# A change to a kernel

A Trainium2 kernel in Tile. Each change is traced through the code before it is run; then its result is given, and at the end why.

## The inputs

From the reference program:

~~~python
D_MODEL = 1024
BATCH = 1
SEQ = 512
DEPTH = 1
HEAD_DIM = 64
MIX_WIDTH = D_MODEL
ATTN_WIDTH = MIX_WIDTH // 2
ATTN_Q_HEADS = ATTN_WIDTH // HEAD_DIM
ATTN_KV_HEADS = 2
KV_WIDTH = ATTN_KV_HEADS * HEAD_DIM
WINDOW = 128
ATTN_BLOCK = 128
RWKV_WIDTH = MIX_WIDTH // 4
RWKV_HEADS = RWKV_WIDTH // HEAD_DIM
DECAY_LORA = 64
ICLR_LORA = 64
RWKV_LN_EPS = 64e-5
GLA_VAL_WIDTH = MIX_WIDTH // 4
GLA_HEADS = 4
GLA_VAL_DIM = GLA_VAL_WIDTH // GLA_HEADS
GLA_KEY_WIDTH = GLA_VAL_WIDTH // 2
GLA_KEY_DIM = GLA_KEY_WIDTH // GLA_HEADS
GLA_GATE_LORA = 16
GLA_GATE_NORMALIZER = 16.0
GLA_CHUNK = 64
IN_SPLITS = (ATTN_WIDTH, KV_WIDTH, KV_WIDTH, ATTN_WIDTH,
             3 * RWKV_WIDTH, RWKV_WIDTH,
             GLA_KEY_WIDTH, GLA_KEY_WIDTH, GLA_VAL_WIDTH, GLA_VAL_WIDTH)
IN_WIDTH = 2 * ATTN_WIDTH + 2 * KV_WIDTH + 4 * RWKV_WIDTH + 2 * GLA_KEY_WIDTH + 2 * GLA_VAL_WIDTH
NORM_EPS = 1e-6
DEPTH_2 = 2
N_META = 16
BLOCK_Q = 128
ROPE_THETA = 10000.0
RMS_EPS = 1e-6
def setup_inputs(seed=0):
    out = dict(first_inputs(seed))
    for name, value in second_inputs(seed + 1).items():
        if name != "x":
            out[name + "_2"] = value
    return out
def setup_inputs(seed=0):
    import zlib
    import numpy as np
    out = dict(_drawn_inputs(seed))
    spreads = {}
    factors = {'attn_sinks': 4.357,
     'rwkv_mu_w': 8.0,
     'rwkv_a0': 4.001,
     'rwkv_k_k': 5.165,
     'rwkv_k_a': 2.887,
     'rwkv_ln_w': 3.394,
     'rwkv_ln_b': 4.687,
     'gla_gk_b': 3.448,
     'gla_norm_w': 3.373,
     'da_lambda_q1_2': 8.0,
     'da_subln_2': 3.265,
     'dsa_norm_2': 4.327,
     'dsa_idx_k_norm_2': 5.623,
     'ffn_norm_2': 2.877,
     'ffn_conv_b_2': 2.923}
    for name, (base, spread) in spreads.items():
        noise = np.random.default_rng([zlib.crc32(name.encode()), seed]).standard_normal(out[name].shape)
        drawn = base * np.exp(spread * noise) if base else spread * noise
        out[name] = __import__('jax').numpy.asarray(drawn.astype(out[name].dtype))
    for name, factor in factors.items():
        out[name] = (out[name] * factor).astype(out[name].dtype)
    return out
~~~

## The kernel

This version passes the check below. Parts that the changes do not touch are left out, as marked.

~~~python
import math
from contextlib import ExitStack
import numpy as np
import concourse.bass as bass
import concourse.tile as tile
from concourse import mybir
F32 = mybir.dt.float32
F32R = mybir.dt.float32r
BF16 = mybir.dt.bfloat16
AF = mybir.ActivationFunctionType
OP = mybir.AluOpType
AX = mybir.AxisListType
PSUM = bass.MemoryType.PSUM
P = 128
D = 1024
KT = 8
L = 512
NM = 16
T = L + NM
TH = T // 2
F = 2816
FT = F // P
NEG = -1.0e30
QT = [(0, 16, 16)] + [(16 + P * i, P, 16 + P * (i + 1)) for i in range(4)]
TB = [(P * i, min(P, T - P * i)) for i in range(5)]
VECS = [("ada_b", 24), ("norm_pre", 8), ("norm_post", 8), ("mu_rkv", 6), ("mu_w", 8), ("mu_a", 8),
        ("w0", 2), ("a0", 2), ("k_k", 2), ("k_a", 2), ("r_k", 2), ("ln_w", 2), ("ln_b", 2), ("gk_b", 1),
        ("gla_w", 1), ("da_norm", 8), ("subln", 1), ("dsa_norm", 8), ("idx_norm", 1), ("ffn_norm", 16),
        ("final", 8)]
VOFF = {}
# ... lines 31 to 34 left out
NV = _o
FIRST = (2, 0, 4, 3, 1, 5)
class Kern:
    def __init__(self, tc, I, out, dbg=None):
        self.tc, self.nc, self.I, self.out, self.dbg = tc, tc.nc, I, out, dbg or {}
        self.n = 0
    def tap(self, name, t):
        if name in self.dbg:
            self.nc.sync.dma_start(self.dbg[name], t)
    def nm(self, s):
        self.n += 1
        return f"{s}_{self.n}"
    def t(self, tag, shape, dtype=F32, bufs=None, pool=None):
        pool = pool or self.tp
        kw = {"bufs": bufs} if bufs is not None else {}
        return pool.tile(list(shape), dtype, name=self.nm(tag), tag=tag, **kw)
    def vec(self, name, i, rows=slice(0, P)):
        o = VOFF[name] + i
        return self.vecs[rows, o:o + 1]
    def wraw(self):
        return self.t("wraw", [P, KT, P], bufs=3)
    def wload(self, src, m, k0=0, kt=KT, cols=P, to=None):
        w = to if to is not None else self.wraw()
        self.nc.sync.dma_start(w[:, :kt, :cols], src[m, :, k0:k0 + kt, :cols])
        return w[:, :kt, :cols]
    def wsplit(self, w, m=P, kt=KT, eng=None, own=False):
        hi, lo = (self.r4([P, KT, P], F32R) if own else
                  self.t(n, [P, KT, P], F32R, bufs=2) for n in ("whi", "wlo"))
        self.nc.scalar.copy(hi[:, :kt, :m], w)
        (eng or self.nc.vector).tensor_tensor(lo[:, :kt, :m], w, hi[:, :kt, :m].bitcast(F32), op=OP.subtract)
        return hi, lo
    def mm3(self, ps, w, x, m=P, halves=((0, TH), (TH, TH)), start=True, stop=True, kt=KT, ks=None):
        nc = self.nc
        whi, wlo = w
        for k in ks or range(kt):
            xh, xl = x[k]
            for j, (a, b) in enumerate(((whi, xh), (whi, xl), (wlo, xh))):
                for h, (o, n) in enumerate(halves):
                    nc.tensor.matmul(ps[:m, h, :n], a[:, k, :m], b[:, o:o + n],
                                     start=start and k == 0 and j == 0,
                                     stop=stop and k == kt - 1 and j == 2)
    def mmtile(self):
        return self.t("mm", [P, 2, 512], pool=self.ps, bufs=2)
    def attile(self):
        return self.t("at", [P, 2, 512], pool=self.ps, bufs=2)
    def split(self, src, hi, lo):
        self.nc.scalar.copy(hi, src)
        self.nc.vector.tensor_tensor(lo, src, hi.bitcast(F32), op=OP.subtract)
    def token_sums(self, sq, tb=TB):
        ps = self.attile()
        for i, (o, n) in enumerate(tb):
            self.nc.tensor.matmul(ps[:n, 0, i:i + 1], sq[:, o:o + n], self.ones[:sq.shape[0], 0:1], start=True, stop=True)
        return ps
    def rsqrt_tok(self, ps, n, scale, eps):
        nc = self.nc
        ms = self.t("small", [P, 8], bufs=6)
        nc.gpsimd.memset(ms, 1.0)
        if self.tail:
            nc.vector.tensor_scalar(ms[:, :n - 1], ps[:, 0, :n - 1], scale, eps, op0=OP.mult, op1=OP.add)
            nc.vector.tensor_scalar(ms[:16, n - 1:n], ps[:16, 0, n - 1:n], scale, eps, op0=OP.mult, op1=OP.add)
        else:
            nc.vector.tensor_scalar(ms[:, :n], ps[:, 0, :n], scale, eps, op0=OP.mult, op1=OP.add)
        rs = self.t("small", [P, 8], bufs=6)
        nc.gpsimd.tensor_tensor(rs[:, :n], ms[:, :n], self.mhalf[:, :n], op=OP.pow)
        return rs
    def bcast_tok(self, rs, tb=TB):
        ps = self.attile()
        nc = self.nc
        for i, (o, n) in enumerate(tb):
            for h in range(2):
                a, b = max(o, h * TH), min(o + n, (h + 1) * TH)
                if a < b:
                    nc.tensor.matmul(ps[:, h, a - h * TH:b - h * TH], rs[:n, i:i + 1].to_broadcast([n, P]),
                                     self.ident[:n, a - o:b - o], start=True, stop=True)
        return ps
    def gained(self, t, name, i):
        g = self.vec(name, i)
        hi, lo = self.htile(), self.htile()
        self.nc.scalar.activation(hi, t, AF.Copy, scale=g)
        self.nc.vector.scalar_tensor_tensor(lo, t, g, hi.bitcast(F32), op0=OP.mult, op1=OP.subtract)
        return hi, lo
    def entry(self, x, name=None, off=0, parts=None):
        nc = self.nc
        made, acc, rs = parts is not None, [], []
        parts = parts or []
        def tile(k):
            if name and not made:
                parts.append(self.gained(x[k], name, off + k))
            if not acc:
                acc.append(self.t("acc", [P, T], bufs=1, pool=self.sp))
                nc.scalar.activation(acc[0], x[k], AF.Square)
            else:
                sq = self.tmp()
                nc.scalar.activation(sq, x[k], AF.Square)
                (nc.gpsimd if made and k % 2 else nc.vector).tensor_tensor(acc[0], acc[0], sq, op=OP.add)
        def scale():
            if not rs:
                ps = self.rsqrt_sums(acc[0], 1.0 / D, 1e-6)
                rs.append(self.t("rsb", [P, T], bufs=1, pool=self.sp))
                nc.scalar.copy(self.v2(rs[0]), ps[:, :, :TH])
                if self.cos:
                    nc.vector.tensor_tensor(self.cos, self.cos, rs[0], op=OP.mult)
                    nc.vector.tensor_tensor(self.sin, self.sin, rs[0], op=OP.mult)
            return rs[0]
        return tile, lambda: (parts, scale)
    def htile(self):
        return self.t("h", [P, T], F32R, bufs=16)
    def rsqrt_sums(self, sq, scale, eps):
        self.tail = True
        return self.bcast_tok(self.rsqrt_tok(self.token_sums(sq), 5, scale, eps))
    @staticmethod
    def v2(ap):
        return ap.rearrange("p (a b) -> p a b", a=2)
    def r2(self, n=L):
        return self.t("r2", [P, 516], bufs=self.r2_bufs, pool=self.bp)[:, :n]
    def r4(self, shape, dtype=F32):
        return self.t("r4", shape, dtype, bufs=self.r4_bufs, pool=self.bp)
    def b2(self, n=L):
        return self.t("b2", [P, L], bufs=self.b2_bufs, pool=self.bp)[:, :n]
    def s2(self, n=L):
        return self.t("s2", [P, L], bufs=self.s2_bufs, pool=self.bp)[:, :n]
    def ar(self):
        return self.t("ar", [P, 1088], bufs=2, pool=self.bp)
    def pj(self):
        return self.t("pj", [P, L], bufs=2, pool=self.ps)
    def rp(self):
        return self.t("rp", [P, L], bufs=3, pool=self.ps)
    def gb(self):
        return self.t("gb", [P, L], bufs=1, pool=self.ps)
    def sb(self):
        return self.t("sb", [P, L], bufs=2, pool=self.ps)
    def proj1(self, m):
        ps = self.pj()
        self.mm3(ps[:, None, :], self.wsplit(self.wload(self.I["w_in"], m)), self.h1, halves=((0, L),))
        return ps
    def rsqrt1(self, sq, scale, eps, n, psum, guard=False):
        nc = self.nc
        sq = sq if isinstance(sq, list) else [sq]
        rhs = self.ones[:, 0:1] if n == 1 else self.blk2
        ps = psum()[:, :4 * n].rearrange("p (a b) -> p a b", b=n)
        last = len(sq) - 1
        for j, t in enumerate(sq):
            for i in range(4):
                nc.tensor.matmul(ps[:, i], t[:, i * P:(i + 1) * P], rhs, start=j == i == 0, stop=j == last and i == 3)
        r = self.t("sm1", [P, 4, 2], bufs=4, pool=self.bp)[:, :, :n]
        if guard:
            nc.vector.tensor_scalar(r, ps, eps, None, op0=OP.max)
        else:
            nc.scalar.activation(r, ps, AF.Copy, scale=scale, bias=eps)
        nc.gpsimd.tensor_tensor(r, r, self.mhalf[:, :4 * n].rearrange("p (a b) -> p a b", b=n), op=OP.pow)
        ps = psum()
        m = P // n
        for j in range(n):
            for i in range(4):
                nc.tensor.matmul(ps[j * m:(j + 1) * m, i * P:(i + 1) * P],
                                 r[:, i, j:j + 1].to_broadcast([P, m]), self.ident, start=True, stop=True)
        return ps
    def gate2(self, m, tag="gt", bufs=4):
        ps = self.proj1(m)
        g = self.t(tag, [P, L], bufs=bufs, pool=self.bp)
        self.nc.scalar.activation(g, ps, AF.Tanh, scale=0.5)
        self.nc.vector.scalar_tensor_tensor(g, g, 1.0, ps, op0=OP.add, op1=OP.mult)
        return g
    def ada(self, m, cact):
        w = self.wraw().rearrange("p a b -> p (a b)")
        self.nc.sync.dma_start(w, self.I["ada_wT"][m])
        col = self.t("ada", [P, 1], bufs=2, pool=self.bp)
        self.nc.vector.scalar_tensor_tensor(w, w, 1.0, cact, op0=OP.mult, op1=OP.mult, accum_out=col)
        return col
    def prepare(self, x):
        nc, I = self.nc, self.I
        V = nc.vector
        sc = lambda n, w: self.t(n, [P, w], bufs=1, pool=self.bp)
        cact, th = self.r4([P, D]), self.ar()[:, :D]
        nc.scalar.dma_start(cact, I["c"].to_broadcast([P, D]))
        nc.scalar.activation(th, cact, AF.Tanh, scale=0.5)
        V.scalar_tensor_tensor(cact, th, 1.0, cact, op0=OP.add, op1=OP.mult)
        V.tensor_scalar(cact, cact, 0.5, None, op0=OP.mult)
        xs = [t[:, NM:] for t in x]
        acc = self.b2()
        for k in range(KT):
            sq = self.b2() if k else acc
            nc.scalar.activation(sq, xs[k], AF.Square)
            if k:
                V.tensor_tensor(acc, acc, sq, op=OP.add)
        scale, shift, self.gate = sc("scale", 8), sc("shift", 8), sc("gate", 8)
        b1 = sc("b1", 8)
        V.tensor_scalar(b1, self.vecs[:, VOFF["ada_b"] + 8:VOFF["ada_b"] + 16], 1.0, None, op0=OP.add)
        self.h1, self.first = [], []
        rsb = self.b2()
        nc.scalar.copy(rsb, self.rsqrt1(acc, 1.0 / D, 1e-6, 1, self.sb))
        for k in range(KT + 1):
            if k < KT:
                s, b = scale[:, k:k + 1], shift[:, k:k + 1]
                V.tensor_scalar(s, self.ada(8 + k, cact), b1[:, k:k + 1], self.vec("norm_pre", k), op0=OP.add,
                                op1=OP.mult)
                V.tensor_scalar(b, self.ada(k, cact), self.vec("ada_b", k), None, op0=OP.add)
                (nc.gpsimd if k % 2 else V).tensor_tensor(xs[k], xs[k], rsb, op=OP.mult)
                nc.scalar.activation(xs[k], xs[k], AF.Identity, scale=s, bias=b)
            if k < 6:
                to = self.ar()[:, :D].rearrange("p (a b) -> p a b", a=KT) if k < 4 else None
                w = self.wload(I["w_in"], FIRST[k], to=to)
                self.first.append(self.wsplit(w, own=k < 4, eng=nc.gpsimd if k < 4 else V))
            if k:
                hi, lo = self.htile(), self.htile()
                self.split(xs[k - 1], hi[:, :L], lo[:, :L])
                self.h1.append((hi, lo))
        self.cact = cact
    def gates(self):
        for k in range(KT):
            self.nc.vector.tensor_scalar(self.gate[:, k:k + 1], self.ada(16 + k, self.cact), self.vec("ada_b", 16 + k),
                                         self.vec("norm_post", k), op0=OP.add, op1=OP.mult)
    def rwkv(self, out):
        nc, I = self.nc, self.I
        A, V = nc.scalar.activation, nc.vector
        c0 = math.exp(-0.5)
        col = lambda n, w: self.t(n, [P, w], bufs=1, pool=self.bp)
        half = col("half", 4)
        V.tensor_scalar(half[:, 0:2], self.vecs[:, VOFF["w0"]:VOFF["w0"] + 2], 0.5, None, op0=OP.mult)
# ... lines 254 to 257 left out
        pss = [self.rp(), self.rp(), self.rp(), self.pj(), self.pj(), self.sb()]
        for k in range(KT):
            for ps, w in zip(pss, self.first):
                self.mm3(ps[:, None, :], w, self.h1, halves=((0, L),), ks=(k,))
        for m, ps in zip(FIRST, pss):
            zt = self.r2(1 + L)
            nc.gpsimd.memset(zt[:, 0:1], 0.0)
            nc.scalar.copy(zt[:, 1:], ps)
            if m < 4:
                d = self.r2()
            else:
                d = self.t("vz", [P, 64 + L], bufs=2, pool=self.bp)
                nc.gpsimd.memset(d[:, :64], 0.0)
                d = d[:, 64:]
            V.tensor_tensor(d, zt[:, 0:L], zt[:, 1:], op=OP.subtract)
            V.scalar_tensor_tensor(d, d, self.vec("mu_rkv", m), zt[:, 1:], op0=OP.mult, op1=OP.add)
            z[m] = d
        raw = self.wload(I["lora"], 0)
        mu = self.wraw()
        for j, n in enumerate(("mu_w", "mu_a")):
            m = self.vecs[:, VOFF[n]:VOFF[n] + 8]
            nc.gpsimd.tensor_tensor(mu[:, :, 64 * j:64 * j + 64], raw[:, :, 64 * j:64 * j + 64],
                            m[:, :, None].to_broadcast([P, KT, 64]), op=OP.mult)
        nc.gpsimd.tensor_tensor(raw, raw, mu, op=OP.subtract)
        pl = [self.pj(), self.pj()]
        for ps, w in zip(pl, (raw, mu)):
            self.mm3(ps[:, None, :], self.wsplit(w, eng=nc.gpsimd), self.h1, halves=((0, L),))
        lora = self.r2()
        nc.scalar.copy(lora, pl[0])
# ... lines 287 to 292 left out
        nc.scalar.dma_start(self.gk2, I["gk2"])
        gate = [self.gate2(m) for m in (6, 7)]
        self.gates()
        yield
        bonus, AR, BK, G = [], [], [], []
        GM = {}
        for hp in range(2):
# ... lines 300 to 310 left out
            V.tensor_tensor_scan(cs, self.rmask, sg, 0.0, op0=OP.mult, op1=OP.add)
            V.tensor_tensor(cm, cs, sg, op=OP.subtract)
            A(cm, cm, AF.Exp, scale=-c0)
            eL, emL = sg, self.r2()
            A(eL, cs, AF.Exp, scale=-c0)
            A(emL, cs, AF.Exp, scale=c0)
            g8 = self.t("g8", [P, 8], bufs=2, pool=self.bp)
            V.tensor_copy(g8, eL[:, 63::64])
            G.append(g8)
            sq = cs
            A(sq, k, AF.Square, scale=self.vec("k_k", hp))
# ... lines 322 to 360 left out
        md = self.dp.tile([4, 64, 8, 64], F32, name="md", tag="md")
# ... lines 362 to 370 left out
        X16, tmp = xd[:, 0], Db[:, 1]
# ... lines 372 to 378 left out
        xdd = self.dp.tile([P, 2, 16, 16], F32, name="xdd", tag="xdd")
# ... lines 380 to 383 left out
        X, XT = half8(), half8()
# ... lines 385 to 430 left out
        def small(f, hh):
            v = eight()
            for c in range(8):
                for hp in range(2):
                    lhsT, rhs = f(hp, c)
                    nc.tensor.matmul(v[hps[hp], c], lhsT, rhs, start=True, stop=True)
            return v
# ... lines 438 to 451 left out
        lo, hi = [slice(64 * hp, 64 * hp + 32) for hp in range(2)], [slice(64 * hp + 32, 64 * hp + 64) for hp in range(2)]
# ... lines 453 to 480 left out
        S = self.r4([P, 8, 2, 64])
# ... lines 482 to 528 left out
    def gla(self, out):
        nc, I = self.nc, self.I
        A, V = nc.scalar.activation, nc.vector
        ps = self.pj()
# ... lines 533 to 536 left out
        A(q, self.proj1(8), AF.Copy, scale=32 ** -0.5)
# ... lines 538 to 544 left out
        A(az, az, AF.Exp, scale=-1.0)
# ... lines 546 to 551 left out
        A(eg, az, AF.Exp, scale=-i16)
        A(eb, nb, AF.Exp, scale=-i16)
# ... lines 554 to 559 left out
        def tokens(t, dst):
            ps = self.gb()
            for i in range(4):
                nc.tensor.transpose(ps[:, i * P:(i + 1) * P], t[:, i * P:(i + 1) * P], self.ident)
            nc.scalar.copy(dst, ps.rearrange("p (a b) -> p a b", a=4))
        tk = self.dp.tile([4, P, 3, P], F32, name="tk", tag="tk")
# ... lines 566 to 578 left out
        A(ke, ke, AF.Exp, scale=i16)
        V.tensor_tensor(ke, k, ke, op=OP.mult)
        lev = []
        for n in (32, 16):
            t = self.b2()
            t3, nb3 = (a.rearrange("p (c t) -> p c t", t=2 * n) for a in (t, nb))
            C = L // (2 * n)
# ... lines 586 to 603 left out
        kb, gb, qb = blk
# ... lines 605 to 616 left out
        ad = self.dp.tile([P, 256], F32, name="ad", tag="ad")
        nc.sync.dma_start(ad, Ab)
        yield
        AT = [self.b2().rearrange("p (h a t) -> p h a t", h=2, a=4) for _ in range(2)]
# ... lines 621 to 645 left out
        S = self.b2().rearrange("p (c t) -> p c t", c=8)
# ... lines 647 to 657 left out
        for hp in range(2):
# ... lines 659 to 674 left out
            sq = self.b2()
            A(sq, y, AF.Square)
            rs = self.rsqrt1(sq, 1.0 / 64, 1e-5, 2, self.gb)
            V.scalar_tensor_tensor(y, y, self.vec("gla_w", 0), rs, op0=OP.mult, op1=OP.mult)
            V.scalar_tensor_tensor(out[hp], y, 0.5, gate[hp], op0=OP.mult, op1=OP.mult)
            yield
    def swa(self, out):
        nc, I = self.nc, self.I
        A, V = nc.scalar.activation, nc.vector
# ... lines 684 to 688 left out
        ps = self.sb()
        for i in range(4):
            nc.tensor.transpose(ps[:, i * P:(i + 1) * P], vT[:, i * P:(i + 1) * P], self.ident)
        nc.scalar.copy(vt, ps.rearrange("p (a b) -> p a b", a=4))
        sink = self.t("sink", [P, 8], bufs=1, pool=self.bp)
        nc.scalar.dma_start(sink, I["sinks"].to_broadcast([P, 8]))
        def scores(j, n):
            if n == 0:
                q[j] = out[j]
                A(q[j], self.proj1(14 + j), AF.Copy, scale=0.125)
                g[j] = self.gate2(20 + j, "gs", 2)
            k0 = max(0, n - 1) * P
            w = (n + 1) * P - k0
            p = self.s2().rearrange("p (a b) -> p a b", a=2)
            for g2 in range(2):
# ... lines 704 to 707 left out
                V.scalar_tensor_tensor(p[:, g2, :w], self.dist[:, 256 - w:], -(2.0 ** -(h + 1.0)), ps[:, :w],
                                       op0=OP.mult, op1=OP.add)
            sm = self.t("sm8", [P, 8], bufs=4, pool=self.bp)
            V.tensor_reduce(sm[:, 0:2], p[:, :, :w], axis=AX.X, op=OP.max)
            V.tensor_tensor(sm[:, 0:2], sm[:, 0:2], sink[:, j::4], op=OP.max)
            V.tensor_tensor(sm[:, 2:4], sink[:, j::4], sm[:, 0:2], op=OP.subtract)
            V.tensor_scalar(sm[:, 0:2], sm[:, 0:2], -1.0, None, op0=OP.mult)
            A(sm[:, 2:4], sm[:, 2:4], AF.Exp)
# ... lines 716 to 746 left out
    def first_block(self, x):
        nc, I = self.nc, self.I
        ctx = ExitStack()
        self.r2_bufs, self.r4_bufs, self.b2_bufs, self.s2_bufs = 10, 10, 12, 7
        self.bp = ctx.enter_context(self.tc.tile_pool(name="b1", bufs=1))
        self.dp = ctx.enter_context(self.tc.tile_pool(name="scratch", bufs=1, space=bass.MemoryType.DRAM))
        self.ps = ctx.enter_context(self.tc.tile_pool(name="psum1", bufs=1, space=PSUM))
        for k in range(KT):
            nc.sync.dma_start(x[k][:, NM:], I["xT"][k * P:(k + 1) * P])
        c = lambda n, w: (lambda t: (nc.scalar.dma_start(t, I[n]), t)[1])(self.t(n, [P, w], bufs=1, pool=self.bp))
        self.prepare(x)
        self.rmask, self.blk2, self.blk128, self.dist = c("rmask", L), c("blk2", 2), c("blk128", P), c("dist", 256)
        self.gmask, self.m16 = c("gmask", P), c("m16", 64)
        if "h1" in self.dbg:
            for k in range(KT):
                nc.sync.dma_start(self.dbg["h1"][k * P:(k + 1) * P], self.h1[k][0][:, :L].bitcast(F32))
        outs = [t[:, NM:] for t in x]
        for _ in self.rwkv(outs[4:6]):
            pass
        steps = [iter(self.gla(outs[6:8])), iter(self.swa(outs[:4]))]
        for i in [0, 1, 1] * 8:
            next(steps[i], None)
        for br in steps:
            for _ in br:
                pass
        parts = []
        for j, o in enumerate(outs):
            if "yc" in self.dbg:
                nc.sync.dma_start(self.dbg["yc"][j * P:(j + 1) * P], o)
            hi, lo = self.htile(), self.htile()
            self.split(o, hi[:, :L], lo[:, :L])
            parts.append((hi, lo))
        y = []
        for m in range(KT):
            ps = self.pj()
            self.mm3(ps[:, None, :], self.wsplit(self.wload(I["w_out"], m)), parts, halves=((0, L),))
            sq = self.b2()
            nc.scalar.activation(sq, ps, AF.Square)
            t = self.r2()
            nc.scalar.activation(t, ps, AF.Copy, scale=self.gate[:, m:m + 1])
            if m:
                nc.vector.tensor_tensor(acc, acc, sq, op=OP.add)
            else:
                acc = sq
            y.append(t)
            nc.scalar.dma_start(x[m], I["xTm"][m * P:(m + 1) * P])
        rsb = self.rsqrt1(acc, 1.0 / D, 1e-6, 1, self.sb)
        self.parts = []
        for m in range(KT):
            nc.vector.tensor_tensor(y[m], y[m], rsb, op=OP.mult)
            (nc.gpsimd if m % 2 else nc.vector).tensor_tensor(x[m][:, NM:], x[m][:, NM:], y[m], op=OP.add)
            self.parts.append(self.gained(x[m], "da_norm", m))
        ctx.close()
    def rope(self, ps, out):
        nc = self.nc
        raw = self.tmp()
        rot = self.tmp()
        nc.scalar.copy(self.v2(raw), ps[:, :, :TH])
        for b in range(4):
            nc.sync.dma_start(rot[32 * b:32 * b + 32], raw[32 * (b ^ 1):32 * (b ^ 1) + 32])
        nc.vector.tensor_tensor(self.v2(out), ps[:, :, :TH], self.v2(self.cos), op=OP.mult)
        nc.vector.tensor_tensor(rot, rot, self.sin, op=OP.mult)
        nc.vector.tensor_tensor(out, out, rot, op=OP.add)
    def tmp(self):
        return self.t("tmp", [P, T], bufs=4, pool=self.sp)
    def stacked(self, t, dup):
        nc = self.nc
        raw = self.t("dup", [P, 2, T], bufs=1, pool=self.ap)
        hs = [slice(0, 64), slice(64, P)]
        for c, s in enumerate(hs):
            for o in hs:
                nc.sync.dma_start(raw[o, c], t[s])
        if dup:
            hi, lo = (self.ks() for _ in range(2))
            nc.scalar.copy(hi, raw)
            nc.vector.tensor_tensor(lo, raw, hi.bitcast(F32), op=OP.subtract)
            return hi, lo
        hi = self.t("qs", [P, 2, T], F32R, bufs=2, pool=self.ap)
        nc.scalar.activation(hi, raw, AF.Copy, scale=0.125)
        for c, s in enumerate(hs):
            o = hs[1 - c]
            nc.vector.scalar_tensor_tensor(hi[o, c], raw[o, c], 0.125, hi[o, c].bitcast(F32), op0=OP.mult,
                                           op1=OP.subtract)
        return hi
    def ks(self):
        return self.t("ks", [P, 2, T], F32R, bufs=4, pool=self.ap)
    def head_proj(self, W, h, hx, scale, o, eng=None):
        raws = [self.wload(W, 8 * j + h) for j in range(3)]
        res = [o, self.t("tk", [P, T], bufs=self.ahead, pool=self.ap), self.t("tv", [P, T], bufs=self.ahead, pool=self.ap)]
        for j in range(3):
            ps = self.mmtile()
            self.mm3(ps, self.wsplit(raws[j], eng=eng), hx)
            rsb = scale()
            if j < 2:
                self.rope(ps, res[j])
            else:
                self.nc.vector.tensor_tensor(self.v2(res[j]), ps[:, :, :TH], self.v2(rsb), op=OP.mult)
        return res
    def v_tokens(self, vT):
        nc = self.nc
        ps = self.attile()
        f = ps.rearrange("p a b -> p (a b)")
        for j, (o, n) in enumerate(TB):
            nc.tensor.transpose(f[:n, j * P:(j + 1) * P], vT[:, o:o + n], self.ident)
        vt = self.t("vtok", [P, 5, P], bufs=2, pool=self.ap)
        nc.scalar.copy(vt[:, 0:4], f[:, 0:512].rearrange("p (a b) -> p a b", b=P))
        nc.scalar.copy(vt[:16, 4], f[:16, 512:640])
        return vt
    def scores(self, q, k, i, bias):
        nc = self.nc
        o, r, nk = QT[i]
        pieces = [(0, nk)] if nk <= 512 else [(0, TH), (TH, TH)]
        one = self.attile() if nk <= 512 else None
        res = []
        for c in range(2):
            ps = one or self.attile()
            for h, (k0, n) in enumerate(pieces):
                b = bias(i, k0, n)
                y = ps[:r, c if one else h]
                w = max(n, 256)
                for j in range(2):
                    nc.tensor.matmul(y[:, :w], q[:, c, o:o + r], k[j][:, c, k0:k0 + w], start=j == 0,
                                     stop=j == 1 and b is None)
                if b:
                    nc.tensor.matmul(y[:, b[0]:n], b[1], b[2], start=False, stop=True)
            if not one:
                res.append((ps[:r, :, :TH], (c,)))
        return res or [(one[:r, :, :nk], (0, 1))]
    def ptile(self, i):
        return self.t(f"p{i}", [P, 2, QT[i][2]], bufs=2, pool=self.ap)
    def softmax(self, q, k, i, bias):
# ... lines 878 to 882 left out
        for ps, cs in self.scores(q, k, i, bias):
            if len(cs) == 2:
                nc.vector.tensor_reduce(m[:r, 0:2], ps, axis=AX.X, op=OP.max, negate=True)
                for c in cs:
                    nc.scalar.activation(p[:r, c, :nk], ps[:, c], AF.Exp, bias=m[:r, c:c + 1],
                                         accum_out=sm[:r, c:c + 1])
            else:
                c = cs[0]
                nc.vector.tensor_reduce(m[:r, c:c + 1], ps, axis=AX.XY, op=OP.max, negate=True)
# ... lines 892 to 895 left out
    def transposed(self, ptiles):
        nc = self.nc
        aT = self.t("aT", [P, 1280], bufs=2, pool=self.ap)
        last = self.t("aTl", [16, 5, 16], bufs=2, pool=self.ap)
        main, off = [], []
        o = 0
        for j in range(4):
            n = 512 - P * j
            main.append(aT[:, o:o + n])
            off.append(o - P * j)
            o += n
        pa = self.attile()
# ... lines 908 to 924 left out
        for j in range(4):
            (nc.vector.tensor_copy if j % 2 else nc.scalar.copy)(main[j][:, 384 - P * j:512 - P * j], fb[:, j, :])
        for j in range(3):
            (nc.vector.tensor_copy if j % 2 else nc.scalar.copy)(main[j][:, 256 - P * j:384 - P * j], fb[:, 4 + j, :])
        return main, last
    def pv(self, ps, vt, aT, cols, rows):
# ... lines 931 to 949 left out
    def tables(self):
        self.cos = self.t("cos", [P, T], bufs=1, pool=self.ap)
        self.sin = self.t("sin", [P, T], bufs=1, pool=self.ap)
        self.nc.scalar.dma_start(self.cos, self.I["cos"])
        self.nc.scalar.dma_start(self.sin, self.I["sin"])
    def diff_attention(self, x, finish, tile):
        nc, I = self.nc, self.I
        ctx = ExitStack()
        self.ap = ctx.enter_context(self.tc.tile_pool(name="da", bufs=1))
# ... lines 959 to 973 left out
        hx, scale = finish()
        def bias(i, k0, n):
            o, r, nk = QT[i]
            a, d = max(nk - r, k0), nk - r
            if a >= k0 + n:
                return None
            return a - k0, self.identb[:r, :r], self.tri[:r, a - d:k0 + n - d]
        def subln(o, sq):
            pr = self.rsqrt_sums(sq, 1.0 / P, 1e-6)
            nc.vector.tensor_tensor(self.v2(o), self.v2(o), pr[:, :, :TH], op=OP.mult)
        O = [self.t(f"o{h}", [P, T], bufs=1, pool=self.ap) for h in range(8)]
        proj, st, sqs = {}, {}, {}
        def project(h):
            if h < 8:
                proj[h] = self.head_proj(I["da_w_qkv"], h, hx, scale, O[h])
        def stack(h):
            if h < 8:
                st[h] = self.stacked(proj[h][0], False), self.stacked(proj[h][1], True)
# ... lines 992 to 1017 left out
        ctx.close()
    def out_proj(self, w, O, x, tile):
        nc = self.nc
        parts = []
# ... lines 1022 to 1032 left out
    def dsa_attention(self, x, finish, tile):
        nc, I = self.nc, self.I
        ctx = ExitStack()
        self.ap = ctx.enter_context(self.tc.tile_pool(name="dsa", bufs=1))
        self.ahead = 4
        self.tables()
        hx, scale = finish()
        W = I["dsa_w_in"]
        ps = self.mmtile()
        self.mm3(ps, self.wsplit(self.wload(W, 28, cols=72), m=72), hx, m=72)
# ... lines 1043 to 1047 left out
        sq = self.tmp()
# ... lines 1049 to 1061 left out
        ps = self.attile()
# ... lines 1063 to 1067 left out
        at = self.t("aT", [P, 1280], bufs=2, pool=self.ap)
        acc = {i: at[:, 64 * i * (i - 1):64 * i * (i + 1)] for i in range(1, 5)}
        for m in range(4):
            ps = self.mmtile()
            self.mm3(ps, self.wsplit(self.wload(W, 24 + m)), hx)
            qi = self.tmp()
            self.rope(ps, qi)
            for i in range(1, 5):
# ... lines 1076 to 1083 left out
                for c in range(2):
                    hd = 8 * i + 2 * m + c
                    if m == 0 and c == 0:
                        nc.vector.tensor_scalar(acc[i][:, :n], rl[:, 0, :n], wi[:, hd:hd + 1], None, op0=OP.mult)
                    else:
                        nc.vector.scalar_tensor_tensor(acc[i][:, :n], rl[:, c, :n], wi[:, hd:hd + 1], acc[i][:, :n],
                                                       op0=OP.mult, op1=OP.add)
        O = [self.t(f"o{h}", [P, T], bufs=1, pool=self.ap) for h in range(8)]
        proj, st = {}, {}
        def project(h, eng=None):
            if h < 8:
                proj[h] = self.head_proj(W, h, hx, scale, O[h], eng)
        def stack(h):
            if h < 8:
                st[h] = self.stacked(proj[h][0], False), self.stacked(proj[h][1], True)
        for h in range(self.ahead):
            project(h, nc.gpsimd)
        stack(0)
        keep = {}
        for i in range(1, 5):
            o, r, nk = QT[i]
            n = nk - 16
            w = acc[i][:, :n]
            nc.gpsimd.affine_select(out=w[:, n - P:n], in_=w[:, n - P:n], compare_op=OP.is_ge, fill=-3.0e38,
                                    base=0, pattern=[[-1, P]], channel_multiplier=1)
            self.tap(f"idx{i}", w)
# ... lines 1110 to 1113 left out
            kb = self.t(f"keep{i}", [P, nk], BF16, bufs=1, pool=self.ap)
            nc.gpsimd.memset(kb[:, :16], 0.0)
            nc.vector.tensor_scalar(kb[:, 16:], w, -3.2e38, NEG, op0=OP.is_gt, op1=OP.mult)
            nc.vector.tensor_tensor(kb[:, nk - P:], kb[:, nk - P:], self.tri, op=OP.min)
            keep[i] = kb
        def bias(i, k0, n):
            if i == 0:
                return 0, self.identb[:16, :16], self.tri[:16, :16]
            return 0, self.identb, keep[i][:, k0:k0 + n]
        for h in range(8):
            q, k = st[h]
            pt = ([], [])
            for i, (o, r, nk) in enumerate(QT):
                p, rc = self.softmax(q, k, i, bias)
                for c in range(2):
                    a = p[:r, c, :nk]
                    nc.vector.tensor_scalar(a, a, rc[:r, c:c + 1], None, op0=OP.mult)
                    pt[c].append(a)
            project(h + self.ahead)
            stack(h + 1)
# ... lines 1134 to 1138 left out
            nc.scalar.copy(self.v2(O[h]), ps[:, :, :TH])
        self.out_proj(I["dsa_w_o"], O, x, tile)
        ctx.close()
    def conv_ffn(self, x, finish, tile, layer):
        nc, I = self.nc, self.I
        ctx = ExitStack()
        fp = ctx.enter_context(self.tc.tile_pool(name=f"ffn{layer}", bufs=1))
        conv = self.t("conv", [P, 176], bufs=1, pool=fp)
        nc.scalar.dma_start(conv, I["conv"][layer])
        self.cos = None
        hx, scale = finish()
        W = I["ffn_w_up"][layer]
        act = []
        for f in range(FT):
            cv = []
            for s in range(2):
# ... lines 1155 to 1157 left out
                u = self.t("u", [P, 2 + T], bufs=2, pool=fp)
                nc.gpsimd.memset(u[:, 0:2], 0.0)
                nc.vector.tensor_tensor(self.v2(u[:, 2:]), ps[:, :, :TH], self.v2(rsb), op=OP.mult)
                m = s * FT + f
                cw = [conv[:, 44 * j + m:44 * j + m + 1] for j in range(4)]
                t = self.tmp()
                nc.scalar.activation(t, u[:, 2:], AF.Identity, bias=cw[3], scale=cw[2])
                nc.vector.scalar_tensor_tensor(t, u[:, 1:1 + T], cw[1], t, op0=OP.mult, op1=OP.add)
                nc.vector.scalar_tensor_tensor(t, u[:, 0:T], cw[0], t, op0=OP.mult, op1=OP.add)
                cv.append(t)
            g, v = cv
            th = self.tmp()
            nc.scalar.activation(th, g, AF.Tanh, scale=0.5)
            nc.vector.scalar_tensor_tensor(th, th, 1.0, g, op0=OP.add, op1=OP.mult)
            nc.vector.scalar_tensor_tensor(v, th, 0.5, v, op0=OP.mult, op1=OP.mult)
            hi = self.t("ahi", [P, T], F32R, bufs=FT, pool=fp)
            lo = self.t("alo", [P, T], F32R, bufs=FT, pool=fp)
            self.split(v, hi, lo)
            act.append((hi, lo))
        Wd = I["ffn_w_down"][layer]
        KS = [(0, 8), (8, 8), (16, 6)]
        for m in range(KT):
            ps = self.mmtile()
            for j, (o, n) in enumerate(KS):
                w = self.wsplit(self.wload(Wd, m, o, n), kt=n)
                self.mm3(ps, w, act[o:o + n], kt=n, start=j == 0, stop=j == 2)
            nc.vector.tensor_tensor(self.v2(x[m]), self.v2(x[m]), ps[:, :, :TH], op=OP.add)
            tile(m)
        ctx.close()
    def second_block(self, x):
        pool = self.tc.tile_pool
        with pool(name="second", bufs=1) as self.sp, pool(name="psum2", bufs=2, space=PSUM) as self.ps:
            self.layers(x)
    def layers(self, x, steps="0123"):
        kinds = [(self.diff_attention, (), "da_norm", 0), (self.conv_ffn, (0,), "ffn_norm", 0),
                 (self.dsa_attention, (), "dsa_norm", 0), (self.conv_ffn, (1,), "ffn_norm", 8), (None, (), None, 0)]
        kinds = [kinds[int(i)] for i in steps] + kinds[4:]
        nc = self.nc
        c = lambda n, s, d=F32: self.t(n, s, d, bufs=1, pool=self.sp)
        self.identb = c("identb", [P, P], BF16)
        nc.vector.tensor_copy(self.identb, self.ident)
        self.tri = c("tri", [P, P], BF16)
        nc.gpsimd.memset(self.tri, 0.0)
        nc.gpsimd.affine_select(out=self.tri, in_=self.tri, compare_op=OP.is_ge, fill=NEG, base=0,
                                pattern=[[-1, P]], channel_multiplier=1)
        tile, finish = self.entry(x, *kinds[0][2:], self.parts)
        for k in range(KT):
            tile(k)
        for (step, args, _, _), (_, _, name, off) in zip(kinds, kinds[1:]):
            tile, then = self.entry(x, name, off)
            step(x, finish, tile, *args)
            finish = then
        self.cos = None
        rsb = finish()[1]()
        for k in range(KT):
            y = self.tmp()
            nc.vector.scalar_tensor_tensor(y, x[k], self.vec("final", k), rsb, op0=OP.mult, op1=OP.mult)
            nc.sync.dma_start(self.out[k * P:(k + 1) * P, :], y[:, NM:])
    def tapx(self, name, x):
        if name in self.dbg:
            for k in range(KT):
                self.nc.sync.dma_start(self.dbg[name][k * P:(k + 1) * P], x[k])
    def setup(self, ctx):
        tc, nc, I = self.tc, self.nc, self.I
        self.parts = self.cos = None
        self.cp = ctx.enter_context(tc.tile_pool(name="const", bufs=1))
        self.tp = ctx.enter_context(tc.tile_pool(name="work", bufs=6))
        c = lambda n, s, d=F32: self.cp.tile(list(s), d, name=n, tag=n)
        self.vecs = c("vecs", [P, NV])
        nc.sync.dma_start(self.vecs, I["vecs"])
        self.ident = c("ident", [P, P])
        nc.scalar.dma_start(self.ident, I["ident"])
        self.ones = c("ones", [P, P])
        nc.vector.memset(self.ones, 1.0)
        self.mhalf = c("mhalf", [P, 16])
        nc.vector.memset(self.mhalf, -0.5)
def pack(inputs):
    f = lambda n: np.asarray(inputs[n], np.float32)
    col = lambda a: np.ascontiguousarray(a.reshape(-1, P).T)
    v = {
        "ada_b": f("ada_b"), "norm_pre": f("norm_pre"), "norm_post": f("norm_post"),
        "mu_rkv": f("rwkv_mu_rkv"), "mu_w": f("rwkv_mu_w"), "mu_a": f("rwkv_mu_a"), "w0": f("rwkv_w0"),
        "a0": f("rwkv_a0"), "k_k": f("rwkv_k_k"), "k_a": f("rwkv_k_a"), "r_k": f("rwkv_r_k"),
        "ln_w": f("rwkv_ln_w"), "ln_b": f("rwkv_ln_b"), "gk_b": f("gla_gk_b"),
        "gla_w": np.concatenate([f("gla_norm_w")] * 2), "da_norm": f("da_norm_2"), "subln": f("da_subln_2"),
        "dsa_norm": f("dsa_norm_2"), "idx_norm": np.concatenate([f("dsa_idx_k_norm_2")] * 2),
        "ffn_norm": f("ffn_norm_2"), "final": f("final_norm_2"),
    }
    A = {"vecs": np.concatenate([col(v[n]) for n, _ in VECS], axis=1)}
    inv = (10000.0 ** (-np.arange(0, 64, 2, dtype=np.float32) / np.float32(64))).astype(np.float32)
    ang = np.arange(T, dtype=np.float32)[None, :] * inv[:, None]
    cos, sin = np.cos(ang).astype(np.float32), np.sin(ang).astype(np.float32)
    A["cos"] = np.concatenate([cos] * 4)
    A["sin"] = np.concatenate([-sin, sin] * 2)
    A["ident"] = np.eye(P, dtype=np.float32)
    A["lam"] = np.concatenate([f("da_lambda_q1_2"), f("da_lambda_k1_2"), f("da_lambda_q2_2"), f("da_lambda_k2_2")])
    def tiles(w):
        k, m = w.shape
        w = np.concatenate([w, np.zeros((k, -m % P), np.float32)], axis=1)
        return w.reshape(k // P, P, -1, P).transpose(2, 1, 0, 3)
# ... lines 1258 to 1271 left out
    A["lora"] = tiles(np.concatenate([f("rwkv_w1")[0], f("rwkv_a1")[0], f("gla_gk1")[0]], axis=1))
    A["w2"], A["a2"], A["gk2"] = f("rwkv_w2")[0], f("rwkv_a2")[0], f("gla_gk2")[0]
    A["conv"] = np.stack([np.concatenate([col(w), col(b)], axis=1)
                          for w, b in zip(f("ffn_conv_w_2"), f("ffn_conv_b_2"))])
    A["sinks"] = f("attn_sinks")
    i, j = np.arange(P)[:, None], np.arange(256)[None, :]
    dist = i - j + P
    A["dist"] = np.where((dist >= 0) & (dist < P), dist, 1e32).astype(np.float32)
    A["rmask"] = np.tile((np.arange(L) % 64 != 0).astype(np.float32), (P, 1))
    A["blk2"] = np.kron(np.eye(2), np.ones((64, 1))).astype(np.float32)
    A["blk128"] = np.kron(np.eye(2), np.ones((64, 64))).astype(np.float32)
    s, t = np.arange(64)[:, None], np.arange(64)[None, :]
    A["gmask"] = np.tile(np.concatenate([s < t, s <= t], axis=1), (2, 1)).astype(np.float32)
    A["m16"] = np.tile(((s // 16) % 2 == 1) & (t // 16 == s // 16 - 1), (2, 1)).astype(np.float32)
    A["i16"] = np.tile(np.eye(16, dtype=np.float32).reshape(1, 256), (P, 1))
    A["xT"] = f("x")[0].T
    A["xTm"] = np.concatenate([f("meta_tokens_2").T, A["xT"]], axis=1)
    return {n: np.ascontiguousarray(a) for n, a in A.items()}
def body(tc, I, out):
    k = Kern(tc, I, out)
    with ExitStack() as ctx:
        k.setup(ctx)
        xp = ctx.enter_context(tc.tile_pool(name="x", bufs=1))
        x = [xp.tile([P, T], F32, name=f"x{j}", tag=f"x{j}") for j in range(KT)]
        k.first_block(x)
        k.second_block(x)
def kernel(**inputs):
    import concourse.bacc as bacc
    from concourse.bass_utils import run_bass_kernel_spmd
    A = pack(inputs)
    nc = bacc.Bacc("TRN2", target_bir_lowering=False, num_devices=1)
    I = {n: nc.dram_tensor(f"in_{n}_dram", a.shape, mybir.dt.from_np(a.dtype), kind="ExternalInput").ap()
         for n, a in A.items()}
    out = nc.dram_tensor("out_0_dram", (D, L), F32, kind="ExternalOutput").ap()
    with tile.TileContext(nc) as tc:
        body(tc, I, out)
    r = run_bass_kernel_spmd(nc, [{f"in_{n}_dram": a for n, a in A.items()}], core_ids=[0])
    return np.ascontiguousarray(r.results[0]["out_0_dram"].T)[None]
~~~

## The check

Each version is built for the chip and then run in the instruction-level simulator with its race detector on. The run must end, and the outputs must be finite and agree with the reference within bounds. A version can fail by a data race, a semaphore race, a deadlock, NaN or inf, wrong values, a read of memory that it has not written, or a refusal by the build. The simulator fills memory that was never written with NaN and refuses most reads of bytes that still belong to an earlier tile. Tile gives a tile its slot at its first write; tiles of one tag take their slots in the order in which the code first writes them, while other ready work may be reordered; a deadlock over slots is found when the kernel is built. The race detector takes semaphore waits and drains, with what follows from them, as order. Queue order serves between TensorE's matmuls and transposes, except in the row-tile case below; on another engine it does not order a compute instruction's write after an earlier compute instruction's read, whatever the distance. It also counts as data races, when nothing orders them, two engines on one PSUM bank and 32-partition quadrant, reads included; two matmuls from different row tiles of one tiling mode into one bank and quadrant; and two Pool instructions in which different Q7 cores both read or both write the same 16 partitions, the cores being counted from each operand's start partition. A wait on an engine's compute instruction covers its earlier compute instructions. Most reads of SBUF or PSUM bytes last written under another tensor's name are refused, padding included.

## Change 1, to the kernel above

~~~diff
--- before.py
+++ after.py
@@ -107,29 +107,27 @@
                     nc.tensor.matmul(ps[:, h, a - h * TH:b - h * TH], rs[:n, i:i + 1].to_broadcast([n, P]),
                                      self.ident[:n, a - o:b - o], start=True, stop=True)
         return ps
-    def gained(self, t, name, i):
-        g = self.vec(name, i)
-        hi, lo = self.htile(), self.htile()
-        self.nc.scalar.activation(hi, t, AF.Copy, scale=g)
-        self.nc.vector.scalar_tensor_tensor(lo, t, g, hi.bitcast(F32), op0=OP.mult, op1=OP.subtract)
-        return hi, lo
-    def entry(self, x, name=None, off=0, parts=None):
+    def entry(self, x, name=None, off=0, tmp=None, second=None):
         nc = self.nc
-        made, acc, rs = parts is not None, [], []
-        parts = parts or []
+        tmp, second = tmp or self.tmp, second or nc.vector
+        parts, rs = [], []
+        acc = self.t("acc", [P, T], bufs=1)
         def tile(k):
-            if name and not made:
-                parts.append(self.gained(x[k], name, off + k))
-            if not acc:
-                acc.append(self.t("acc", [P, T], bufs=1, pool=self.sp))
-                nc.scalar.activation(acc[0], x[k], AF.Square)
+            if name:
+                g = self.vec(name, off + k)
+                hi, lo = self.htile(), self.htile()
+                nc.scalar.activation(hi, x[k], AF.Copy, scale=g)
+                nc.vector.scalar_tensor_tensor(lo, x[k], g, hi.bitcast(F32), op0=OP.mult, op1=OP.subtract)
+                parts.append((hi, lo))
+            if k == 0:
+                nc.scalar.activation(acc, x[k], AF.Square)
             else:
-                sq = self.tmp()
+                sq = tmp()
                 nc.scalar.activation(sq, x[k], AF.Square)
-                (nc.gpsimd if made and k % 2 else nc.vector).tensor_tensor(acc[0], acc[0], sq, op=OP.add)
+                (second if k % 2 else nc.vector).tensor_tensor(acc, acc, sq, op=OP.add)
         def scale():
             if not rs:
-                ps = self.rsqrt_sums(acc[0], 1.0 / D, 1e-6)
+                ps = self.rsqrt_sums(acc, 1.0 / D, 1e-6)
                 rs.append(self.t("rsb", [P, T], bufs=1, pool=self.sp))
                 nc.scalar.copy(self.v2(rs[0]), ps[:, :, :TH])
                 if self.cos:
@@ -791,12 +789,13 @@
             y.append(t)
             nc.scalar.dma_start(x[m], I["xTm"][m * P:(m + 1) * P])
         rsb = self.rsqrt1(acc, 1.0 / D, 1e-6, 1, self.sb)
-        self.parts = []
+        tile, finish = self.entry(x, "da_norm", 0, lambda: self.t("r4", [P, T], bufs=self.r4_bufs, pool=self.bp), nc.gpsimd)
         for m in range(KT):
             nc.vector.tensor_tensor(y[m], y[m], rsb, op=OP.mult)
             (nc.gpsimd if m % 2 else nc.vector).tensor_tensor(x[m][:, NM:], x[m][:, NM:], y[m], op=OP.add)
-            self.parts.append(self.gained(x[m], "da_norm", m))
+            tile(m)
         ctx.close()
+        return finish
     def rope(self, ps, out):
         nc = self.nc
         raw = self.tmp()
@@ -1184,11 +1183,11 @@
             nc.vector.tensor_tensor(self.v2(x[m]), self.v2(x[m]), ps[:, :, :TH], op=OP.add)
             tile(m)
         ctx.close()
-    def second_block(self, x):
+    def second_block(self, x, finish):
         pool = self.tc.tile_pool
         with pool(name="second", bufs=1) as self.sp, pool(name="psum2", bufs=2, space=PSUM) as self.ps:
-            self.layers(x)
-    def layers(self, x, steps="0123"):
+            self.layers(x, finish)
+    def layers(self, x, finish=None, steps="0123"):
         kinds = [(self.diff_attention, (), "da_norm", 0), (self.conv_ffn, (0,), "ffn_norm", 0),
                  (self.dsa_attention, (), "dsa_norm", 0), (self.conv_ffn, (1,), "ffn_norm", 8), (None, (), None, 0)]
         kinds = [kinds[int(i)] for i in steps] + kinds[4:]
@@ -1200,9 +1199,10 @@
         nc.gpsimd.memset(self.tri, 0.0)
         nc.gpsimd.affine_select(out=self.tri, in_=self.tri, compare_op=OP.is_ge, fill=NEG, base=0,
                                 pattern=[[-1, P]], channel_multiplier=1)
-        tile, finish = self.entry(x, *kinds[0][2:], self.parts)
-        for k in range(KT):
-            tile(k)
+        if not finish:
+            tile, finish = self.entry(x, *kinds[0][2:])
+            for k in range(KT):
+                tile(k)
         for (step, args, _, _), (_, _, name, off) in zip(kinds, kinds[1:]):
             tile, then = self.entry(x, name, off)
             step(x, finish, tile, *args)
@@ -1219,7 +1219,7 @@
                 self.nc.sync.dma_start(self.dbg[name][k * P:(k + 1) * P], x[k])
     def setup(self, ctx):
         tc, nc, I = self.tc, self.nc, self.I
-        self.parts = self.cos = None
+        self.cos = None
         self.cp = ctx.enter_context(tc.tile_pool(name="const", bufs=1))
         self.tp = ctx.enter_context(tc.tile_pool(name="work", bufs=6))
         c = lambda n, s, d=F32: self.cp.tile(list(s), d, name=n, tag=n)
@@ -1293,8 +1293,7 @@
         k.setup(ctx)
         xp = ctx.enter_context(tc.tile_pool(name="x", bufs=1))
         x = [xp.tile([P, T], F32, name=f"x{j}", tag=f"x{j}") for j in range(KT)]
-        k.first_block(x)
-        k.second_block(x)
+        k.second_block(x, k.first_block(x))
 def kernel(**inputs):
     import concourse.bacc as bacc
     from concourse.bass_utils import run_bass_kernel_spmd
~~~

### Trace

1. The hunks in diff order.
   - `entry` loses `parts`, absorbs `gained`, takes `tmp` and `second`, and requests `acc` at once with `self.t("acc", [P, T], bufs=1)`. No `pool=` is given, so the tag moves from `self.sp` ("second") to `self.tp` ("work").
   - `first_block` calls `entry` with a temporary of tag "r4" shape `[P, T]` and `nc.gpsimd`, calls `tile(m)` per m, and returns `finish`.
   - `second_block` and `layers` take `finish`; the eight squares at the start of `layers` run only without it.
   - `setup` drops `self.parts`; `body` chains the two blocks.

2. Is the carried state live when read? `finish()` in `diff_attention` gives `parts` (tag "h", pool "work") and `scale`, which reads `acc`. "work" is entered on the outer `ctx` in `setup`, and `ctx.close()` in `first_block` closes only "b1", "scratch" and "psum1". The tiles survive under their own names. `scale` takes `self.sp` only when called, inside `second_block`, where it is set. The lambda's `self.bp` is used before `ctx.close()`. Closed.

3. Does one slot of "acc" deadlock? `layers` requests the second `acc` before `step` runs, but the slot is taken at first write.
   - First trip: acc 1 is written by `tile(0)` in `first_block`, added to for k = 1..7, and read by `token_sums` in the first `scale()`, which `head_proj` calls in `project(0)`.
   - acc 2 is first written by `tile(0)` during the output projection; part of `out_proj` is left out, but `tile` is passed there after the heads are projected.
   - Middle trip: `conv_ffn` calls `finish()` and uses `rsb` in the f loop, then `tile(m)` after the down projection.
   - Last: acc 5 is written in the second `conv_ffn` and read by `finish()[1]()`.
   The first writes come in code order and each follows the previous reads. Closed.

4. Are the additions ordered and legal? At m = 0 ScalarE writes `acc`. At m = 1 ScalarE writes an "r4" tile and GpSimd executes `tensor_tensor(acc, acc, sq, op=OP.add)`, all SBUF fp32. At m = 2 VectorE adds, and at m = 7 GpSimd again. Tile generates the semaphores for these cross-engine dependencies. Each Q7 core serves the same 16 partitions of every operand, since all start at partition 0. No PSUM operand reaches GpSimd. Closed.

5. Is `x[m]` complete when squared? `nc.scalar.dma_start(x[m], I["xTm"]...)` writes all 528 columns, the add changes columns 16..527, then `tile(m)` reads all. The old code squared the same final value later. The name `acc` in `first_block` is a local of that function, distinct from the closure's. Values agree. The local name `tile` hides the module only inside `first_block`, which uses no module attribute. Closed.

6. Do the "r4" and "h" slots serve? An "r4" slot is 4096 bytes because of `[P, D]`; `[P, T]` needs 2112, so the tag does not grow, and each `sq` is released after its add. "h" has 16 slots: the pairs in the output projection's `parts` take 16 and are free after its matmuls, before `tile(0)`; the next 16 hold the new pairs, as `gained` did. Closed.

7. Does SBUF still hold the first block? "acc" formerly lived in "second", which opens after "b1" closes. It now lives in "work", beside "b1". `[P, 528]` fp32 is 2112 bytes per partition. The bytes per partition of the printed tags follow.
   - const: the VECS counts sum to 120, so `vecs` is 480; `ident` 512, `ones` 512, `mhalf` 64. Total 1568.
   - x: 8 × 2112 = 16896.
   - work without acc: wraw 3 × 4096 = 12288; whi and wlo 4 × 4096 = 16384; h 16 × 2112 = 33792. Total 62464. "small" is 6 × 32 = 192 but is first used in the second block, so it may or may not count here.
   - b1: r2 10 × 2064 = 20640; r4 10 × 4096 = 40960; b2 12 × 2048 = 24576; s2 7 × 2048 = 14336; ar 2 × 4352 = 8704; gt 4 × 2048 = 8192; gs 2 × 2048 = 4096; vz 2 × 2304 = 4608. Subtotal 126112.
   - b1 constants: rmask 2048, blk2 8, blk128 512, dist 1024, gmask 512, m16 256. Subtotal 4360.
   - b1 small ones: sm1 128, sm8 128, g8 64, sink 32, ada 8, scale, shift, gate and b1 128, half 16. Subtotal 504.
   b1 comes to 130976.

8. The sum before the change is 1568 + 16896 + 62464 + 130976 = 211904, or 212096 with "small". The Trainium skill's SBUF page gives 224 KiB active per partition less a 16 KiB descriptor scratch, about 208 KiB usable: 229376 − 16384 = 212992. The passing code thus has at most 1088 bytes left, and tags in the left-out lines can only lower that. This agrees with the passing constant: the kernel builds, just inside the limit.

9. After the change the sum is 211904 + 2112 = 214016, which is 1024 bytes over 212992 without "small", and 1216 over with it. Does anything printed shrink to pay for this? `self.r2_bufs, self.r4_bufs, self.b2_bufs, self.s2_bufs = 10, 10, 12, 7` stays. The `acc` removed from "second" frees space only after "b1" is gone. `self.parts` held "h" tiles, still 16 slots. Could a short lifetime let `acc` escape the overlap? Its first write, in `tile(0)`, precedes `ctx.close()`, and it must persist into the next block, so its bytes coexist with "b1". The suspicion stands.

10. Second block: "acc" moves between two pools that are both open there, so that total is unchanged. No fault there.

11. Weighing: order, lifetime, operand legality and arithmetic all close. The one fault is the extra 2112 bytes beside "b1", where at most 1088 are free by the printed tags. It does not depend on a schedule and is met when pools are placed, before any simulation. The uncertainty is how the allocator counts the exact limit. The forecast is a refusal by the build for lack of SBUF space.

Verdict before the run: the build refuses it (chance of passing: 9 in 100).

### Result

The version was refused by the build.

~~~text
ValueError: Not enough space for pool "b1" with 128.21875 kb per partition, max_allocated=0 in MemoryType.SB. There was 126.5625 kb per partition left
  Pool allocated at kernel.py:749
  line 1306, in kernel: body(tc, I, out)
  line 1292, in body: with ExitStack() as ctx:
~~~

## Trying a fix

Step 9 found it: "acc" in "work" takes 2112 bytes beside "b1". The message's 128.21875 kb wanted against 126.5625 kb left is a 1696-byte shortage. `gate2` reserves four 2048-byte "gt" slots; the RWKV pair is dead before `gla` starts, so one can go.

~~~diff
--- before.py
+++ after.py
@@ -188,5 +188,5 @@
                                  r[:, i, j:j + 1].to_broadcast([P, m]), self.ident, start=True, stop=True)
         return ps
-    def gate2(self, m, tag="gt", bufs=4):
+    def gate2(self, m, tag="gt", bufs=3):
         ps = self.proj1(m)
         g = self.t(tag, [P, L], bufs=bufs, pool=self.bp)
~~~

Dropping one "gt" slot frees 2048 bytes, so "b1" needs 126.21875 kb and 352 bytes remain. `rwkv` is exhausted before `gla` is stepped, and each likely holds only two gates; `swa` passes "gs" and 2 itself. First writes in code order therefore find a slot. The remaining risk is an unprinted user of "gt", or a fault in the later run that the refusal hid. Chance of passing: 87 in 100.

The patched version passed the check.

The run confirms, in the simulator and not on a chip, that the pools fit and three "gt" slots suffice. The patch cures the fault: "acc" stays in "work". It gives up one buffer, and with it some room for `gla` gates beside the RWKV ones. The `gla` calls of `gate2` and the last uses of RWKV's `gate` are left out, so the lifetimes were partly a guess.

## Why change 1 failed

A pool is placed whole: its slots, with every tag's `bufs`, must fit beside the pools then open, however briefly each tile lives. The refusal of "b1" shows this rule. Before the change, `pool=self.sp` protected these lines: it put the tile in "second", which opens only after `ctx.close()` has freed "b1".

On a chip. The build refuses this version, so no program exists and nothing reaches a chip.

The trace in hindsight. The forecast was right, and steps 7 to 9 decided it. Their sums were lower bounds: "b1" is 320 bytes larger than the printed sum of 130976. The margin bounded by 1088 was in fact 416, and the excess found as 1024 or 1216 was 1696.

With "small" counted, the printed outer pools and `acc` hold 83232 bytes; added to the 129600 left, that gives 212832, 160 below the assumed limit. The printed sums thus match the limit closely but not exactly.

Step 3, on the order of first writes to "acc", rests partly on left-out lines of `out_proj`. The patched version, which keeps the moved "acc" and the "r4" temporaries, built and passed, which bears out steps 3 and 6.

To carry over. When a change moves a tile from a pool opened later into one that stays open across an earlier block, add its bytes to that block's peak, and compare with the space left there in bytes.
